# A change to a kernel

A Trainium2 kernel in raw Bass. Each change is traced through the code before it is run; then its result is given, and at the end why.

## The inputs

From the reference program:

~~~python
D_MODEL = 1024
BATCH = 1
SEQ = 512
DEPTH = 2
HEAD_DIM = 64
GRID_W = 64
NA_HEADS = 4
NA_WIN_ROWS = 8
NA_WIN_COLS = 16
DIL_HEADS = 6
DIL_PATTERNS = ((128, 1), (512, 4), (2048, 16))
DIL_Q_BLOCK = 128
CONV_CH = 384
CONV_WIDTH = 31
ROPE_THETA = 10000.0
NORM_EPS = 1e-6
NEG_INF = -1e30
NA_W = NA_HEADS * HEAD_DIM
DIL_W = DIL_HEADS * HEAD_DIM
D_MIX = NA_W + DIL_W + CONV_CH
D_IN = 4 * NA_W + 4 * DIL_W + 3 * CONV_CH
kernel_name = "hybrid_na_dilated_conformer_block"
_drawn_inputs = setup_inputs
def setup_inputs(seed: int = 0) -> dict:
    key = jax.random.key(seed)
    ks = jax.random.split(key, 13)
    f32 = jnp.float32
    x = jax.random.normal(ks[0], (BATCH, SEQ, D_MODEL), f32)
    norm_g = 1.0 + 0.01 * jax.random.normal(ks[1], (DEPTH, D_MODEL), f32)
    w_in = jax.random.normal(ks[2], (DEPTH, D_MODEL, D_IN), f32) * D_MODEL ** -0.5
    na_rpb = 0.02 * jax.random.normal(ks[3], (DEPTH, NA_HEADS, 2 * NA_WIN_ROWS - 1, 2 * NA_WIN_COLS - 1), f32)
    conv_w = jax.random.normal(ks[4], (DEPTH, CONV_WIDTH, CONV_CH), f32) * CONV_WIDTH ** -0.5
    conv_b = 0.01 * jax.random.normal(ks[5], (DEPTH, CONV_CH), f32)
    conv_ln_g = 1.0 + 0.01 * jax.random.normal(ks[6], (DEPTH, CONV_CH), f32)
    conv_ln_b = 0.01 * jax.random.normal(ks[7], (DEPTH, CONV_CH), f32)
    pw_w = jax.random.normal(ks[8], (DEPTH, CONV_CH, CONV_CH), f32) * CONV_CH ** -0.5
    pw_b = 0.01 * jax.random.normal(ks[9], (DEPTH, CONV_CH), f32)
    w_out = jax.random.normal(ks[10], (DEPTH, D_MIX, D_MODEL), f32) * D_MIX ** -0.5
    final_g = 1.0 + 0.01 * jax.random.normal(ks[11], (D_MODEL,), f32)
    return {"x": x, "norm_g": norm_g, "w_in": w_in, "na_rpb": na_rpb, "conv_w": conv_w,
            "conv_b": conv_b, "conv_ln_g": conv_ln_g, "conv_ln_b": conv_ln_b, "pw_w": pw_w,
            "pw_b": pw_b, "w_out": w_out, "final_g": final_g}
def setup_inputs(seed=0):
    import zlib
    import numpy as np
    out = dict(_drawn_inputs(seed))
    spreads = {}
    factors = {'norm_g': 8.0,
     'na_rpb': 8.0,
     'conv_b': 8.0,
     'conv_ln_g': 8.0,
     'conv_ln_b': 8.0,
     'pw_b': 8.0,
     'final_g': 5.652}
    for name, (base, spread) in spreads.items():
        noise = np.random.default_rng([zlib.crc32(name.encode()), seed]).standard_normal(out[name].shape)
        drawn = base * np.exp(spread * noise) if base else spread * noise
        out[name] = __import__('jax').numpy.asarray(drawn.astype(out[name].dtype))
    for name, factor in factors.items():
        out[name] = (out[name] * factor).astype(out[name].dtype)
    return out
~~~

## The kernel

This version passes the check below. Parts that the changes do not touch are left out, as marked.

~~~python
from contextlib import ExitStack
import numpy as np
import concourse.bass as bass
from concourse import mybir
F32 = mybir.dt.float32
F32R = mybir.dt.float32r
ALU = mybir.AluOpType
ACT = mybir.ActivationFunctionType
P = 128
SEQ = 512
D = 1024
DEPTH = 2
GRID_W = 64
ROWS = SEQ // GRID_W
HD = 64
NA_HEADS, DIL_HEADS = 4, 6
WIN_COLS = 16
PATTERNS = ((128, 1), (512, 4), (2048, 16))
CONV_CH = 384
TAPS = 31
HALO = TAPS // 2
EPS = 1e-6
NEG = -1e30
KD = D // P
CT = CONV_CH // P
QT = SEQ // P
IN_TILES = [("cb", 0), ("bq", 0), ("ca", 0), ("bk", 0), ("cb", 1), ("ca", 1), ("bq", 1), ("cb", 2), ("bk", 1),
# ... lines 28 to 32 left out
PART_AT = {"aq": 0, "ak": 256, "av": 512, "ag": 768, "bq": 1024, "bk": 1408, "bv": 1792, "bg": 2176,
           "ca": 2560, "cb": 2944, "cg": 3328}
N_IN = len(IN_TILES)
PRE = 9
N_CH = N_IN + CT + KD
SPL = 5
RAW = 4
AHEAD = SPL - 2
CAST_AHEAD = SPL - 1
RAW_AHEAD = AHEAD + RAW
assert N_CH % SPL == 0
def by_engines(c):
    return c < PRE
PAIRS = 5
DPAIRS = DIL_HEADS // 2
UPP = 8
UNITS = PAIRS * UPP
LAG = 2
PROBS = LAG + 2
SLOTS = UNITS + LAG + 1
DUNITS = DPAIRS * UPP
Y_OF_PAIR = [2, 3, 4, 0, 1]
K_ORDER = [2, 3, 4, 0, 5, 6, 1, 7]
NAW = 32
NA_LO = [0, 8, 24, 32]
NKEY = ROWS * NAW
NEG_TILE = 896
PREP = 8 + CT * TAPS + 4 * CT
P_G, P_W, P_B = 0, 8, 8 + CT * TAPS
P_LG, P_LB, P_PB = P_B + CT, P_B + 2 * CT, P_B + 3 * CT
W0_PARTS = {0: (2, 5), 2: (0, 2), 4: (5, KD)}
W0_DUE = [0, 3, 4, KD]
SQ_BETWEEN = {1: 0, 3: 1, 5: 2}
ADD_BETWEEN = {4: 1, 6: 2}
WARM = 13
COL_HALF, BC_HALF = (3, 2), (4, 3)
X_LATE = 6
Y_BEFORE_W = 6
LN_SUM, LN_MEAN, LN_COL, LN_BC, LN_SILU = 24, 25, 28, 30, 31
def taps_in(c=None, n=None):
    if c is not None:
        if c < IN_TILES.index(("ca", 0)):
            return 0
        return 3 if c < PRE - 1 else 2
    if n in (0, 4):
        return 2
    return 3 if n < 12 or n in (12, 16) else 4
def unit(n):
    return n // UPP, n % 2, (n % UPP) // 2
def build(nc, xT, w_in, w_pw, w_out, prm, gfin, nabias, lncnt, rope, out):
    with ExitStack() as ctx:
        def sb(name, shape, dt=F32):
            return ctx.enter_context(nc.sbuf_tensor(name, shape, dt))
        def bank(name):
            return ctx.enter_context(nc.psum_tensor(name, [P, SEQ], F32))
        def sem(name):
            return ctx.enter_context(nc.semaphore(name))
# ... lines 90 to 107 left out
        prob = sb("prob", [P, PROBS, SEQ])
# ... lines 109 to 117 left out
        ident = sb("ident", [P, P])
# ... lines 119 to 125 left out
        rden = sb("rden", [P, 4])
        col = sb("col", [P, QT])
        rcol = sb("rcol", [P, QT])
        ssum = sb("ssum", [P, 2 * QT])
        part = sb("part", [P, QT])
        nhalf = sb("nhalf", [P, QT])
        acc = [bank("acc0"), bank("acc1")]
        sc = [bank("sc0"), bank("sc1")]
        tp = [bank("tp0"), bank("tp1")]
        ob = bank("ob")
        misc = bank("misc")
        raw_in = [sem(f"raw_in{i}") for i in range(RAW)]
        whi_in = [sem(f"whi_in{i}") for i in range(SPL)]
        wlo_in = [sem(f"wlo_in{i}") for i in range(SPL)]
        neg_ready = sem("neg_ready")
        x_in = [sem(f"x_in{k}") for k in range(KD)]
        const_in = sem("const_in")
        par_in = sem("par_in")
# ... lines 144 to 160 left out
        acc_free = sem("acc_free")
# ... lines 162 to 164 left out
        misc_free = sem("misc_free")
# ... lines 166 to 174 left out
        s_ready = sem("s_ready")
        m_ready = sem("m_ready")
        e_ready = sem("e_ready")
        r_ready = sem("r_ready")
        p_ready = sem("p_ready")
        t_ready = sem("t_ready")
        pt_ready = sem("pt_ready")
        pv_done = sem("pv_done")
        pair_final = sem("pair_final")
# ... lines 184 to 189 left out
        x_turned = sem("x_turned")
        x_back = sem("x_back")
# ... lines 192 to 194 left out
        row_squared = sem("row_squared")
        row_col = sem("row_col")
        row_gained = sem("row_gained")
        res_act = sem("res_act")
        res_dve = sem("res_dve")
        MISC_COL, MISC_BC = 0, 1
        MISC_V = {0: [2], 1: [3], 2: [4], 3: [6, 8], 4: [10, 11]}
        MISC_MEAN, MISC_LCOL, MISC_LBC = 5, 7, 9
        MISC_L = 12
        V_AT = {5: (0, 0), 13: (1, 0), 17: (2, 0), 26: (3, 0), 29: (3, 1), 34: (4, 0), 36: (4, 1)}
        ROPES = 2 * DPAIRS
        ADD_L = (KD - 1) + 2 * (CT - 1)
        LN_ADDS = KD - 1 + CT - 1
        SQ_L = KD + CT
        STEPS = CT * (TAPS + 1)
        ACC0 = N_CH + 2
        def chunk_src(l, c):
            if c < N_IN:
                return w_in[l, c], KD
            if c < N_IN + CT:
                return w_pw[l, c - N_IN], CT
            return w_out[l, c - N_IN - CT], KD
        def landed(l, c):
            return 16 * sum(not by_engines(d % N_CH) for d in range(c % SPL, N_CH * l + c + 1, SPL))
        def nth(l, c):
            return sum(by_engines(d % N_CH) == by_engines(c) for d in range(N_CH * l + c + 1))
        def rows_of(c):
            return CT if N_IN <= c < N_IN + CT else KD
        def follows(l, c):
            l, c = (l, c) if c < N_CH else (l + 1, c - N_CH)
            return (l, c) if l < DEPTH else None
        def gate_at(c):
            return 2 * (c - PRE) + 2
        TH_SEQ = [key for _, _, key in sorted(
            [(LN_SILU + 2 * j, 0, ("ln", j)) for j in range(CT)] +
            [(gate_at(c), 1, t) for c, t in enumerate(IN_TILES) if t[0][1] == "g"])]
        TH_L = len(TH_SEQ)
        Y_OF_GATE = {"ag": 0, "bg": 2, "cg": 5}
        def emptied(l, c):
            return ACC0 + N_CH * l + c + 1
        def x_tile(l, k):
            return emptied(l - 1, N_IN + CT + k)
        def score_at(g, b):
            return 0 if g < DPAIRS else NKEY * (b % 2)
        def bank_of(c):
            return sc[c % 2] if c in (2, 3) else acc[c % 2]
        def v_tile(g):
            return IN_TILES.index(("bv", g) if g < DPAIRS else ("av", g - DPAIRS))
        def rope_of(c):
            kind, j = IN_TILES[c]
            return 2 * j + (kind == "bk") if kind in ("bq", "bk") else None
        def qk_of(c):
            kind, j = IN_TILES[c]
            return (j + (kind[0] == "a") * DPAIRS, kind[1] == "k") if kind[1] in "qk" else None
        def hi_at(c):
            if IN_TILES[c][0][0] == "a":
                return 2 * (c - PRE) + 2
            return 2 * (c - PRE) + (6 if c < PRE else 4)
        HI_AT = {hi_at(c): qk_of(c) for c, t in enumerate(IN_TILES) if t[0][1] in "qk"}
        def sum_at(c):
            return c + (2 if c < PRE else 1)
        SUM_AT = {sum_at(c): c for c, t in enumerate(IN_TILES) if t[0] in ("bq", "bk")}
        def tile_at(n):
            return PRE + n // 2, n % 2 == 1
        ROW_BANKS = [(sc[0], sc[1], acc[0], misc), (tp[0], tp[1], ob, acc[1])]
        ROW_PARTS = [(0, [0]), (0, [1]), (0, [2]), (0, [3]), (1, [0]), (1, [1]), (1, [2, 3])]
        LAST = DEPTH - 1
        OUT0 = N_IN + CT
        ROOTS = 2 * DEPTH
        def row_x(a, half):
            return x[:, KD // 2 * half:KD // 2 * (half + 1), a * P:(a + 1) * P]
        def by_tile(t):
            return t.rearrange("p (k t) -> p k t", t=P)
# ... lines 268 to 270 left out
        def _(sp):
            def load(l, c):
                m = nth(l, c) - 1
                if l and c < RAW:
                    sp.wait_ge(tile_done, N_CH * (l - 1) + N_IN + CT + c + 1)
                elif m == RAW:
                    sp.wait_ge(w0_lo, len(W0_PARTS))
                elif m > RAW:
                    sp.wait_ge(lo_ready, m - RAW)
                sp.dma_start(raw[:, m % RAW, :, :], w_in[l, c]).then_inc(raw_in[m % RAW], 16)
            def load_next(l, c):
                f = follows(l, c + RAW_AHEAD)
                if f is not None and by_engines(f[1]):
                    load(*f)
            def load_first(i):
                part = slice(*W0_PARTS[i])
                sp.dma_start(raw[:, 0, part, :], w_in[0, 0][:, part, :]).then_inc(w0_in[i // 2], 16)
            def swap(l, r):
                sp.wait_ge(acc_free, emptied(l, IN_TILES.index(("bk" if r % 2 else "bq", r // 2))))
                for h in range(4):
                    o = 32 * (h ^ 1)
                    sp.dma_start(zsw[32 * h:32 * h + 32, :], zs[o:o + 32, :]).then_inc(swap_in, 16)
            def load_bias(l, un):
                b = un - DUNITS
                sp.wait_ge(m_ready, UNITS * l + (un - 1 if b >= 2 else DUNITS - 4))
                sp.dma_start(bias[:, b % 2, :], nabias[l, b]).then_inc(bias_in[b % 2], 16)
# ... lines 297 to 335 left out
        def _(pe):
            def products(c, a_hi, a_lo, first=0, end=None, order=None, ready=None, used=None):
                slot, to, K = c % SPL, bank_of(c), rows_of(c)
                end = K if end is None else end
                for i in range(first, end):
                    k = i if order is None else order[i]
                    if ready is not None:
                        pe.wait_ge(ready[0], ready[1] + i + 1)
                    nc.tensor.matmul(to[:, :], w_hi[:, slot, k, :], a_hi[:, k, :], start=i == 0, stop=False)
                    nc.tensor.matmul(to[:, :], w_lo[:, slot, k, :], a_hi[:, k, :], start=False, stop=False)
                    last = nc.tensor.matmul(to[:, :], w_hi[:, slot, k, :], a_lo[:, k, :], start=False, stop=i == K - 1)
                    if i == K - 1:
                        last.then_inc(tile_done, 1)
                    elif used is not None:
                        last.then_inc(used, 1)
            def open_tile(l, c):
                if by_engines(c):
                    pe.wait_ge(lo_ready, nth(l, c) - 1)
                else:
                    pe.wait_ge(wlo_in[(N_CH * l + c) % SPL], landed(l, c))
                if c in (2, 3):
                    if l:
                        pe.wait_ge(m_ready, UNITS * l)
                else:
                    pe.wait_ge(acc_free, emptied(l, c - (4 if c in (4, 5) else 2)))
            def in_tile(l, c, first=0, end=KD, ready=None):
                if first == 0 and (l, c) != (0, 0):
                    open_tile(l, c)
                products(c, act_hi, act_lo, first, end, order=K_ORDER, ready=ready)
            def turn_x(k):
                pe.wait_ge(xlo_ready, KD * DEPTH)
                pe.wait_ge(pt_ready, UNITS * LAST)
                if k >= 2:
                    pe.wait_ge(x_back, k - 1)
                for a in range(QT):
                    last = nc.tensor.transpose(tp[k % 2][:, a * P:(a + 1) * P], x[:, k, a * P:(a + 1) * P], ident[:, :])
                last.then_inc(x_turned, 1)
            def row_products(half, kps):
                if kps[0] == 0 and half == 0:
                    pe.wait_ge(m_ready, UNITS * DEPTH)
                    pe.wait_ge(acc_free, emptied(LAST, N_IN + 1))
                    take_misc(LAST, MISC_V[PAIRS - 1][-1] + 1)
                elif kps[0] == 0:
                    pe.wait_ge(pt_ready, UNITS * DEPTH)
                    pe.wait_ge(pair_final, PAIRS * DEPTH)
                    pe.wait_ge(acc_free, emptied(LAST, N_IN + 2))
                ks = [2 * kp + kk for kp in kps for kk in range(2)]
                for i, a in ([(i, a) for a in range(QT) for i in ks] if ks[-1] == KD - 1 else
                             [(i, a) for i in ks for a in range(QT)]):
                    if half == 0:
                        pe.wait_ge(ylo_ready, KD * LAST + i + 1)
                    c, w = OUT0 + KD // 2 * half + i // 2, slice(QT * (i % 2), QT * (i % 2 + 1))
                    slot = c % SPL
                    if a == 0 and i % 2 == 0:
                        pe.wait_ge(wlo_in[slot], landed(LAST, c))
                    to, rows, k = ROW_BANKS[half][a], slice(a * P, (a + 1) * P), K_ORDER[i]
                    nc.tensor.matmul(to[:, :], act_hi[:, k, rows], w_hi[:, slot, w, :], start=i == 0, stop=False)
                    nc.tensor.matmul(to[:, :], act_hi[:, k, rows], w_lo[:, slot, w, :], start=False, stop=False)
                    last = nc.tensor.matmul(to[:, :], act_lo[:, k, rows], w_hi[:, slot, w, :], start=False,
                                            stop=i == KD - 1)
                    if half and i == KD - 1:
                        last.then_inc(rows_done, 1)
                if not half or ks[-1] < KD - 1:
                    last.then_inc(tile_done, 1)
            def take_misc(l, k):
                pe.wait_ge(misc_free, MISC_L * l + k)
            def norm_col(l, k, adds):
                take_misc(l, k)
                pe.wait_ge(add_done, adds)
                for a in range(QT):
                    last = nc.tensor.matmul(misc[:, a * P:a * P + 1], ssq[:, a * P:(a + 1) * P], ones[:, 0:1],
                                            start=True, stop=True)
                last.then_inc(misc_ready, 1)
            def norm_bc(l, k, roots):
                take_misc(l, k)
                pe.wait_ge(pow_ready, roots)
                for a in range(QT):
                    last = nc.tensor.transpose(misc[:, a * P:(a + 1) * P], rcol[:, a:a + 1].to_broadcast([P, P]),
                                               ident[:, :])
                last.then_inc(misc_ready, 1)
            def scores(l, n):
                g, _, b = unit(n)
                if n % UPP == 0:
                    pe.wait_ge(qlo_ready, PAIRS * l + g + 1)
                    pe.wait_ge(klo_ready, PAIRS * l + g + 1)
                if n:
                    pe.wait_ge(m_ready, UNITS * l + n)
                for b in (range(b, b + 1) if g < DPAIRS else range(b, b + 2)):
                    first, w = (0, SEQ) if g < DPAIRS else (ROWS * NA_LO[b], NKEY)
                    at = score_at(g, b)
                    for i, (q, k) in enumerate(((q_hi, k_hi), (q_lo, k_hi), (q_hi, k_lo))):
                        for h in range(2):
                            own = slice(HD * h, HD * (h + 1))
                            last = nc.tensor.matmul(sc[h][:, at:at + w], q[own, g % 2, b * P:(b + 1) * P],
                                                    k[own, g % 2, first:first + w], start=i == 0, stop=i == 2)
                            if i == 2:
                                last.then_inc(s_ready, 1)
            def turn(l, n):
                g, h, b = unit(n)
                pe.wait_ge(p_ready, UNITS * l + n + 1)
                if n >= 2:
                    pe.wait_ge(pt_ready, UNITS * l + n - 1)
                blocks = QT if g < DPAIRS else NKEY // P
                for k in range(blocks):
                    last = nc.tensor.transpose(tp[n % 2][:, k * P:(k + 1) * P],
                                               prob[:, n % PROBS, k * P:(k + 1) * P], ident[:, :])
                last.then_inc(t_ready, 1)
            def turn_v(l, g, rnd):
                pe.wait_ge(acc_free, emptied(l, v_tile(g)))
                take_misc(l, MISC_V[g][rnd])
                for i in range(QT):
                    if g < DPAIRS:
                        src = vT[:, i * P:(i + 1) * P]
                    else:
                        b, half = divmod(rnd * QT + i, 2)
                        first = ROWS * NA_LO[b] + half * P
                        src = vT[:, first:first + P]
                    last = nc.tensor.transpose(misc[:, i * P:(i + 1) * P], src, ident[:, :])
                last.then_inc(misc_ready, 1)
            def values(l, g):
                pe.wait_ge(pt_ready, UNITS * l + UPP * (g + 1))
                pe.wait_ge(misc_free, MISC_L * l + MISC_V[g][-1] + 1)
                if g >= 1:
                    pe.wait_ge(pair_final, PAIRS * l + g)
                if g < DPAIRS:
                    for k in range(QT):
                        for h in range(2):
                            last = nc.tensor.matmul(ob[HD * h:HD * (h + 1), :], v[:, g % 2, k, HD * h:HD * (h + 1)],
                                                    pT[:, h, k, :], start=k == 0, stop=k == QT - 1)
                else:
                    for b in range(QT):
                        for half in range(2):
                            for h in range(2):
                                last = nc.tensor.matmul(ob[HD * h:HD * (h + 1), b * P:(b + 1) * P],
                                                        v[:, g % 2, 2 * b + half, HD * h:HD * (h + 1)],
                                                        pT[:, h, half, b * P:(b + 1) * P],
                                                        start=half == 0, stop=half == 1)
                last.then_inc(pv_done, 1)
            def ln_mean(l):
                take_misc(l, MISC_MEAN)
                pe.wait_ge(add_done, ADD_L * l + LN_ADDS)
                nc.tensor.matmul(misc[:, :], mean_w[:, :], ssq[:, :], start=True, stop=True).then_inc(misc_ready, 1)
# ... lines 478 to 480 left out
            for l in range(DEPTH):
# ... lines 482 to 492 left out
                    if half == BC_HALF[l]:
                        norm_bc(l, MISC_BC, 2 * l + 1)
                    if l == LAST and half % 2 == 0:
                        turn_x(half // 2 - 1)
                for n in range(SLOTS):
                    if n < UNITS:
                        if n % (2 if n < DUNITS else 4) == 0:
                            scores(l, n)
                        in_tile(l, tile_at(n)[0], n % 2 * KD // 2, (n % 2 + 1) * KD // 2)
                    else:
                        c = N_IN + n - UNITS
                        open_tile(l, c)
                        pe.wait_ge(slo_ready, CT * (l + 1))
# ... lines 506 to 530 left out
        def _(act):
            def negate(l, c):
                K = rows_of(c)
                act.wait_ge(whi_in[c % SPL], landed(l, c))
                nc.scalar.activation(w_lo[:, c % SPL, 0:K, :], w_hi[:, c % SPL, 0:K, :].bitcast(F32), ACT.Copy,
                                     scale=-1.0).then_inc(neg_ready, 1)
            def split_hi(l, c):
                m = nth(l, c) - 1
                if N_CH * l + c >= SPL:
                    act.wait_ge(tile_done, N_CH * l + c - SPL + 1)
                act.wait_ge(raw_in[m % RAW], 16 * (m // RAW + (m % RAW > 0)))
                nc.scalar.activation(w_hi[:, c % SPL, :, :], raw[:, m % RAW, :, :], ACT.Copy).then_inc(hi_ready, 1)
            def split_next(l, c):
                f = follows(l, c + AHEAD)
                if f is not None and (f[0] or f[1] > AHEAD):
                    (split_hi if by_engines(f[1]) else negate)(*f)
            def x_there(l, k):
                if l == 0:
                    act.wait_ge(x_in[k], 16)
                else:
                    act.wait_ge(acc_free, x_tile(l, k))
            def first_squares(i):
                nc.scalar.activation(y[:, i, :], x[:, K_ORDER[i], :], ACT.Square).then_inc(sq_ready, 1)
            def squares(l, i, k):
                x_there(l, k)
                if i >= 2:
                    act.wait_ge(add_done, ADD_L * l + max(1, i - 2))
                nc.scalar.activation(sq[:, i % 2, :], x[:, k, :], ACT.Square)\
                    .then_inc(sq_ready, 1)
            def ln_squares(l, j):
                act.wait_ge(misc_free, MISC_L * l + MISC_MEAN + 1)
                if j >= 2:
                    act.wait_ge(add_done, ADD_L * l + LN_ADDS + 1)
                nc.scalar.activation(sq[:, j % 2, :], y[:, KD - CT + j, :], ACT.Square).then_inc(sq_ready, 1)
            def x_hi(l, i):
                k = K_ORDER[i]
                x_there(l, k)
                if l:
                    if i < KD - 1:
                        act.wait_ge(act_used, (KD - 1) * (l - 1) + i + 1)
                    else:
                        act.wait_ge(tile_done, N_CH * l)
                nc.scalar.activation(act_hi[:, k, :], x[:, k, :], ACT.Copy,
                                     scale=par[:, P_G + k:P_G + k + 1]).then_inc(xhi_ready, 1)
            def tanh(l, key, src):
                i = TH_SEQ.index(key)
                act.wait_ge(th_used, TH_L * l + i)
                nc.scalar.activation(th[:, :], src, ACT.Tanh).then_inc(th_ready, 1)
            def exps(l, n):
                w = SEQ if n < DUNITS else NKEY
                act.wait_ge(m_ready, UNITS * l + n + 1)
                nc.scalar.activation(prob[:, n % PROBS, 0:w], prob[:, n % PROBS, 0:w], ACT.Exp, scale=-1.0,
                                     bias=nmx[:, n % 4:n % 4 + 1],
                                     accum_out=den[:, n % 4:n % 4 + 1]).then_inc(e_ready, 1)
            def qk_split(l, g, is_k):
                if g < DPAIRS:
                    act.wait_ge(zc_ready, ROPES * l + 2 * g + is_k + 1)
                else:
                    act.wait_ge(acc_free, emptied(l, IN_TILES.index(("ak" if is_k else "aq", g - DPAIRS))))
                nc.scalar.activation((k_hi if is_k else q_hi)[:, g % 2, :], zc[:, int(is_k), :], ACT.Copy).then_inc(qk_hi, 1)
            def empty_turn(l, n):
                g, h, b = unit(n)
                act.wait_ge(t_ready, UNITS * l + n + 1)
                if n % UPP == 0 and g:
                    act.wait_ge(pv_done, PAIRS * l + g)
                kk = QT if g < DPAIRS else NKEY // P
                nc.scalar.activation(pT[:, h, 0:kk, b * P:(b + 1) * P],
                                     tp[n % 2][:, 0:kk * P].rearrange("p (k t) -> p k t", t=P),
                                     ACT.Copy).then_inc(pt_ready, 1)
            def y_hi(l, i):
                k = K_ORDER[i]
                if i == 0:
                    act.wait_ge(tile_done, N_CH * l + N_IN)
                if k >= KD - CT:
                    act.wait_ge(acc_free, emptied(l, N_IN + k - (KD - CT)))
                else:
                    act.wait_ge(pair_final, PAIRS * l + Y_OF_PAIR.index(k) + 1)
                nc.scalar.activation(act_hi[:, k, :], y[:, k, :], ACT.Copy).then_inc(yhi_ready, 1)
            def v_out(l, g, rnd):
                if g >= 2:
                    act.wait_ge(pv_done, PAIRS * l + g - 1)
                act.wait_ge(misc_ready, MISC_L * l + MISC_V[g][rnd] + 1)
                nc.scalar.activation(v[:, g % 2, rnd * QT:(rnd + 1) * QT, :],
                                     misc[:, :].rearrange("p (k t) -> p k t", t=P), ACT.Copy).then_inc(misc_free, 1)
            def back(k):
                act.wait_ge(x_turned, k + 1)
                nc.scalar.activation(x[:, k, :], tp[k % 2][:, :], ACT.Copy).then_inc(x_back, 1)
            def row_squares(a, half):
                act.wait_ge(row_ready, QT * half + a + 1)
                nc.scalar.activation(y[:, QT * half + a, :], res[:, 2 * a + half, :], ACT.Square,
                                     accum_out=ssum[:, QT * half + a:QT * half + a + 1]).then_inc(row_squared, 1)
            def row_scaled(a):
                act.wait_ge(row_gained, a + 1)
                act.wait_ge(pow_ready, ROOTS + a + 1)
                nc.scalar.activation(res[:, 2 * a, :], res[:, 2 * a, :], ACT.Copy,
                                     scale=rcol[:, a:a + 1]).then_inc(res_act, 1)
            act.wait_ge(consts, 2)
            nc.scalar.activation(th[:, 0:1], ones[:, 0:1], ACT.Copy).then_inc(tables, 1)
            def first_hi(i):
                part = slice(*W0_PARTS[i])
                act.wait_ge(w0_in[i // 2], 16)
                nc.scalar.activation(w_hi[:, 0, part, :], raw[:, 0, part, :], ACT.Copy).then_inc(w0_hi, 1)
            for l in range(DEPTH):
                act.wait_ge(par_in, 16 * (l + 1))
# ... lines 635 to 650 left out
                for c in range(PRE):
# ... lines 652 to 655 left out
                    if kind == "cb":
                        mid = u[:, j, HALO:HALO + SEQ]
                        act.wait_ge(acc_free, emptied(l, c))
                        nc.scalar.activation(mid, mid, ACT.Tanh).then_inc(cbt_ready, 1)
                    if (gk := HI_AT.get(2 * (c - PRE) + 2)) is not None:
                        qk_split(l, *gk)
                for n in range(SLOTS):
                    if n > LAG:
                        empty_turn(l, n - LAG - 1)
                    if n < UNITS:
                        exps(l, n)
                        if n % 2 == 0:
                            split_next(l, tile_at(n)[0])
                    elif n < SLOTS - 1:
                        split_next(l, N_IN + n - UNITS)
                    if n and n in HI_AT:
                        qk_split(l, *HI_AT[n])
                    if n - 1 in V_AT:
# ... lines 674 to 678 left out
                    if phase == 0 and 0 < j <= CT:
                        j -= 1
                        act.wait_ge(th_used, TH_L * l + TH_SEQ.index(("ln", j)) + 1)
                        nc.scalar.activation(s_hi[:, j, :], y[:, KD - CT + j, :], ACT.Copy).then_inc(shi_ready, 1)
                    j, phase = divmod(n - LN_SILU, 2)
                    if phase == 0 and 0 <= j < CT:
# ... lines 685 to 711 left out
        def _(pool):
            def load_hi(l, c):
                src, K = chunk_src(l, c)
                if N_CH * l + c >= SPL:
                    pool.wait_ge(tile_done, N_CH * l + c - SPL + 1)
                pool.dma_start(w_hi[:, c % SPL, 0:K, :], src).then_inc(whi_in[c % SPL], 16)
            def load_lo(l, c):
                src, K = chunk_src(l, c)
                pool.wait_ge(neg_ready, nth(l, c))
                pool.dma_start(w_lo[:, c % SPL, 0:K, :], src, accum_op=ALU.add).then_inc(wlo_in[c % SPL], 16)
            def hi_next(l, c):
                f = follows(l, c + CAST_AHEAD)
                if f is not None and not by_engines(f[1]):
                    load_hi(*f)
            def lo_next(l, c):
                f = follows(l, c + AHEAD)
                if f is not None and not by_engines(f[1]):
                    load_lo(*f)
            def add_squares(l, k, base=0):
                sqs, adds = (SQ_L * l, ADD_L * l) if base == 0 else (SQ_L * l + KD, ADD_L * l + LN_ADDS)
                pool.wait_ge(sq_ready, sqs + k + 1)
                if k >= 2:
                    pool.wait_ge(add_done, adds + k - 1)
                a = sq[:, 0, :] if k == 1 else ssq[:, :]
                nc.gpsimd.tensor_tensor(ssq[:, :], a, sq[:, k % 2, :], ALU.add).then_inc(add_done, 1)
            def root(l, k):
                pool.wait_ge(misc_free, MISC_L * l + k + 1)
                nc.gpsimd.tensor_tensor(rcol[:, :], col[:, :], nhalf[:, :], ALU.pow).then_inc(pow_ready, 1)
            def norm(l, n):
                w = SEQ if n < DUNITS else NKEY
                pool.wait_ge(r_ready, UNITS * l + n + 1)
                nc.gpsimd.tensor_scalar(prob[:, n % PROBS, 0:w], prob[:, n % PROBS, 0:w], rden[:, n % 4:n % 4 + 1],
                                        1.0, ALU.mult, ALU.mult).then_inc(p_ready, 1)
            def rotate(l, r):
                pool.wait_ge(swap_in, 64 * (ROPES * l + r + 1))
                nc.gpsimd.tensor_tensor(zsw, zsw, cs[:, 1, :], ALU.mult).then_inc(t2_ready, 1)
            nc.gpsimd.memset(ident[:, :], 0.0).then_inc(consts, 1)
            nc.gpsimd.memset(ones[:, :], 1.0).then_inc(consts, 1)
            nc.gpsimd.memset(mean_w[:, :], 1.0 / CONV_CH).then_inc(consts, 1)
            nc.gpsimd.memset(nhalf[:, :], -0.5).then_inc(consts, 1)
            pool.wait_ge(consts, 4)
            nc.gpsimd.affine_select(out=ident[:, :], in_=ident[:, :], compare_op=ALU.not_equal, fill=1.0, base=0,
                                    pattern=[[-1, P]], channel_multiplier=1).then_inc(consts, 1)
            for l in range(DEPTH):
                if l == 0:
                    pool.wait_ge(const_in, 32)
                else:
                    add_squares(l, KD - 1)
                root(l, MISC_COL)
                for c in range(PRE):
                    hi_next(l, c)
                    lo_next(l, c)
                    if c and (r := rope_of(c - 1)) is not None:
                        rotate(l, r)
                for n in range(UNITS + 1):
                    if n:
                        norm(l, n - 1)
                    if n < UNITS and n % 2 == 0:
                        hi_next(l, tile_at(n)[0])
                    if n < UNITS and n % 2 == 1:
                        lo_next(l, tile_at(n)[0])
                    if n % 2 and (r := rope_of(tile_at(n - 2)[0])) is not None:
                        rotate(l, r)
                    if n == LN_SUM:
                        pool.wait_ge(conv_step, STEPS * (l + 1))
                        for j in range(1, CT):
                            a = y[:, KD - CT, :] if j == 1 else ssq[:, :]
                            nc.gpsimd.tensor_tensor(ssq[:, :], a, y[:, KD - CT + j, :], ALU.add).then_inc(add_done, 1)
                            pool.wait_ge(add_done, ADD_L * l + KD - 1 + j)
                    if n == LN_MEAN + 1:
                        for j in range(1, CT):
# ... lines 783 to 795 left out
        def _(dve):
            own = [0]
            def step(ins):
                own[0] += 1
                ins.then_inc(dve_own, 1)
                dve.wait_ge(dve_own, own[0])
            def column(l, k, width):
                dve.wait_ge(misc_ready, MISC_L * l + k + 1)
                sums = misc[:, :].rearrange("p (a t) -> p a t", a=QT)[:, :, 0]
                nc.vector.tensor_scalar(col[:, :], sums, 1.0 / width, EPS, ALU.mult, ALU.add).then_inc(misc_free, 1)
            def take_factor(l):
                dve.wait_ge(misc_ready, MISC_L * l + MISC_BC + 1)
                nc.vector.tensor_copy(rstd[:, :], misc[:, :]).then_inc(misc_free, 1)
                dve.wait_ge(misc_free, MISC_L * l + MISC_BC + 1)
            def scaled(dst, c, factor):
                return nc.vector.scalar_tensor_tensor(out=dst, in0=bank_of(c)[:, :], scalar=factor, in1=rstd[:, :],
                                                      op0=ALU.mult, op1=ALU.mult)
            def scaled_by_column(dst, c, factor):
                def view(a):
                    return a.rearrange("p (r c) -> p r c", c=GRID_W)
                return nc.vector.scalar_tensor_tensor(out=dst.rearrange("p (c r) -> p r c", c=GRID_W),
                                                      in0=view(bank_of(c)[:, :]), scalar=factor, in1=view(rstd[:, :]),
                                                      op0=ALU.mult, op1=ALU.mult)
# ... lines 819 to 845 left out
                    def by_block(a):
                        return a.rearrange("p (r b c) -> p r b c", b=QT, r=ROWS)
# ... lines 848 to 856 left out
            def rotated(l, r):
                dve.wait_ge(t2_ready, ROPES * l + r + 1)
                dve.wait_ge(dve_own, own[0])
                z = zc[:, r % 2, :]
                nc.vector.tensor_tensor(z, z, zsw, ALU.add).then_inc(zc_ready, 1)
            def split_lo(l, g, is_k):
                dve.wait_ge(qk_hi, 2 * (PAIRS * l + g) + is_k + 1)
                lo, hi = (k_lo, k_hi) if is_k else (q_lo, q_hi)
                nc.vector.tensor_tensor(lo[:, g % 2, :], zc[:, int(is_k), :], hi[:, g % 2, :], ALU.subtract)\
                    .then_inc(klo_ready if is_k else qlo_ready, 1)
# ... lines 867 to 883 left out
                    else:
                        a = y[:, KD - CT + j, :]
                        ins = nc.vector.tensor_tensor(a, a, acc2[:, :], ALU.add)
                    ins.then_inc(conv_step, 1)
            def maxima(l, n):
                g, h, b = unit(n)
                dve.wait_ge(s_ready, UNITS * l + (n + 1 if g < DPAIRS else n // 4 * 4 + 3 + h))
                if n >= PROBS:
                    dve.wait_ge(t_ready, UNITS * l + n - PROBS + 1)
                if g < DPAIRS:
                    w, add = SEQ, cnt[:, P * (QT - 1 - b):P * (QT - 1 - b) + SEQ]
                else:
                    w, i = NKEY, n - DUNITS
                    dve.wait_ge(bias_in[i % 2], 16 * (UPP * l + i // 2 + 1))
                    add = bias[:, i % 2, :]
                at = score_at(g, b)
                nc.vector.tensor_tensor_reduce(out=prob[:, n % PROBS, 0:w], in0=sc[n % 2][:, at:at + w], in1=add, scale=-1.0,
                                               scalar=3e38, op0=ALU.add, op1=ALU.min,
                                               accum_out=nmx[:, n % 4:n % 4 + 1]).then_inc(m_ready, 1)
            def reciprocal(l, n):
                dve.wait_ge(e_ready, UNITS * l + n + 1)
                nc.vector.reciprocal(rden[:, n % 4:n % 4 + 1], den[:, n % 4:n % 4 + 1]).then_inc(r_ready, 1)
            def silu(l, key, t):
                dve.wait_ge(th_ready, TH_L * l + TH_SEQ.index(key) + 1)
                nc.vector.scalar_tensor_tensor(out=t, in0=th[:, :], scalar=1.0, in1=t, op0=ALU.add,
                                               op1=ALU.mult).then_inc(th_used, 1)
            def gated(l, g):
                dve.wait_ge(pv_done, PAIRS * l + g + 1)
                gate = ("bg", g) if g < DPAIRS else ("ag", g - DPAIRS)
                dve.wait_ge(th_used, TH_L * l + TH_SEQ.index(gate) + 1)
# ... lines 914 to 921 left out
            def pointwise(l, j):
                dve.wait_ge(tile_done, N_CH * l + N_IN + j + 1)
                dve.wait_ge(th_used, TH_L * l + TH_SEQ.index(("cg", j)) + 1)
                t = y[:, KD - CT + j, :]
                nc.vector.scalar_tensor_tensor(out=t, in0=acc[(N_IN + j) % 2][:, :],
                                               scalar=par[:, P_PB + j:P_PB + j + 1], in1=t, op0=ALU.add,
                                               op1=ALU.mult).then_inc(acc_free, 1)
            def y_lo(l, i):
                k = K_ORDER[i]
                dve.wait_ge(yhi_ready, KD * l + i + 1)
                nc.vector.tensor_tensor(act_lo[:, k, :], y[:, k, :], act_hi[:, k, :], ALU.subtract)\
                    .then_inc(ylo_ready, 1)
            def add_product(l, k):
                c = N_IN + CT + k
                dve.wait_ge(tile_done, N_CH * l + c + 1)
                nc.vector.tensor_tensor(x[:, k, :], x[:, k, :], bank_of(c)[:, :], ALU.add).then_inc(acc_free, 1)
            def add_squares(l, i):
                dve.wait_ge(sq_ready, SQ_L * l + i + 1)
                if i >= 2:
                    dve.wait_ge(add_done, ADD_L * l + i - 1)
                nc.vector.tensor_tensor(ssq[:, :], sq[:, 0, :] if i == 1 else ssq[:, :], sq[:, i % 2, :],
                                        ALU.add).then_inc(add_done, 1)
            def weights_lo(l, c, first, end):
                m = nth(l, c) - 1
                return nc.vector.tensor_tensor(w_lo[:, c % SPL, first:end, :], raw[:, m % RAW, first:end, :],
                                               w_hi[:, c % SPL, first:end, :], ALU.subtract)
            def split_weights(l, c):
                dve.wait_ge(hi_ready, nth(l, c) - 1)
                weights_lo(l, c, 0, KD).then_inc(lo_ready, 1)
            def weights_next(l, c):
                f = follows(l, c + AHEAD)
                if f is not None and by_engines(f[1]) and (f[0] or f[1] > AHEAD):
                    split_weights(*f)
            def first_sums(i):
                dve.wait_ge(sq_ready, i + 1)
                if i > 1:
                    dve.wait_ge(add_done, i - 1)
                nc.vector.tensor_tensor(ssq[:, :], y[:, 0, :] if i == 1 else ssq[:, :], y[:, i, :],
                                        ALU.add).then_inc(add_done, 1)
            def x_lo(l, i):
                k = K_ORDER[i]
                dve.wait_ge(xhi_ready, KD * l + i + 1)
                nc.vector.scalar_tensor_tensor(out=act_lo[:, k, :], in0=x[:, k, :],
                                               scalar=par[:, P_G + k:P_G + k + 1], in1=act_hi[:, k, :],
                                               op0=ALU.mult, op1=ALU.subtract).then_inc(xlo_ready, 1)
# ... lines 967 to 1064 left out
            def row_sum(a, half):
                nc.vector.tensor_tensor(by_tile(res[:, 2 * a + half, :]), by_tile(ROW_BANKS[half][a][:, :]),
                                        row_x(a, half), ALU.add).then_inc(row_ready, 1)
            def row_column(a):
                dve.wait_ge(row_squared, QT + a + 1)
                nc.vector.scalar_tensor_tensor(out=col[:, a:a + 1], in0=ssum[:, QT + a:QT + a + 1], scalar=1.0 / D,
                                               in1=part[:, a:a + 1], op0=ALU.mult, op1=ALU.add).then_inc(row_col, 1)
            def row_out(a):
                dve.wait_ge(pow_ready, ROOTS + a + 1)
                t = res[:, 2 * a + 1, :]
                nc.vector.scalar_tensor_tensor(out=t, in0=t, scalar=rcol[:, a:a + 1], in1=gf[:, D // 2:], op0=ALU.mult,
                                               op1=ALU.mult).then_inc(res_dve, 1)
# ... lines 1077 to 1093 left out
def by_partition(a):
    *lead, r, c = a.shape
    a = a.reshape(*lead, r // P, P, c // P, P)
    n = len(lead)
    return a.transpose(*range(n), n + 2, n + 1, n, n + 3)
def by_rows(a):
    a = a.reshape(KD, P, 2, D // 2)[K_ORDER]
    return a.reshape(KD // 2, 2, P, 2, D // 2).transpose(3, 0, 2, 1, 4).reshape(KD, P, KD, P)
def dil_table():
    diff = np.arange(NEG_TILE)[None, :] - P * (QT - 1) - np.arange(P)[:, None]
    count = np.zeros(diff.shape, np.int64)
    for w, d in PATTERNS:
        count += (np.abs(diff) <= (w // 2) // d * d) & (diff % d == 0)
    return np.where(count > 0, np.log(np.maximum(count, 1)), NEG).astype(np.float32)
def rope_table():
    half = HD // 2
    ang = np.arange(SEQ)[None, :] * 10000.0 ** (-np.arange(half) * 2.0 / HD)[:, None]
    cos, sin = np.cos(ang), np.sin(ang)
    out = np.stack([np.tile(cos, (4, 1)), np.concatenate([-sin, sin, -sin, sin])], 1)
    return np.ascontiguousarray(out.astype(np.float32))
def na_bias(rpb):
# ... lines 1115 to 1125 left out
    L = rpb.shape[0]
    full = full.reshape(L, NA_HEADS // 2, 2, QT, P, NKEY).transpose(0, 1, 3, 2, 4, 5)
    return np.ascontiguousarray(full.reshape(L, 2 * UPP, P, NKEY))
def kernel(x, norm_g, w_in, na_rpb, conv_w, conv_b, conv_ln_g, conv_ln_b, pw_w, pw_b, w_out, final_g):
# ... lines 1130 to 1133 left out
    def tiles(a):
        return a.reshape(DEPTH, -1, P).transpose(0, 2, 1)
# ... lines 1136 to 1150 left out
    aps = [nc.dram_tensor(k, a.shape, mybir.dt.from_np(a.dtype), kind="ExternalInput").ap() for k, a in arrays.items()]
    aps.append(nc.dram_tensor("out", (QT, P, D), F32, kind="ExternalOutput").ap())
# ... lines 1153 to 1156 left out
~~~

## The check

Each version is built for the chip and then run in the instruction-level simulator with its race detector on. The run must end, and the outputs must be finite and agree with the reference within bounds. A version can fail by a data race, a semaphore race, a deadlock, NaN or inf, wrong values, a read of memory that it has not written, or a refusal by the build. The simulator fills memory that was never written with NaN and refuses most reads of bytes that still belong to an earlier tile. The race detector takes semaphore waits and drains, with what follows from them, as order. Queue order serves between TensorE's matmuls and transposes, except in the row-tile case below; on another engine it does not order a compute instruction's write after an earlier compute instruction's read, whatever the distance. It also counts as data races, when nothing orders them, two engines on one PSUM bank and 32-partition quadrant, reads included; two matmuls from different row tiles of one tiling mode into one bank and quadrant; and two Pool instructions in which different Q7 cores both read or both write the same 16 partitions, the cores being counted from each operand's start partition. A wait on an engine's compute instruction covers its earlier compute instructions. Most reads of SBUF or PSUM bytes last written under another tensor's name are refused, padding included.

## Change 1, to the kernel above

~~~diff
--- before.py
+++ after.py
@@ -130,10 +130,10 @@
         part = sb("part", [P, QT])
         nhalf = sb("nhalf", [P, QT])
         acc = [bank("acc0"), bank("acc1")]
-        sc = [bank("sc0"), bank("sc1")]
-        tp = [bank("tp0"), bank("tp1")]
-        ob = bank("ob")
+        sc = [bank(f"sc{i}") for i in range(4)]
+        tp = bank("tp")
         misc = bank("misc")
+        ob = misc
         raw_in = [sem(f"raw_in{i}") for i in range(RAW)]
         whi_in = [sem(f"whi_in{i}") for i in range(SPL)]
         wlo_in = [sem(f"wlo_in{i}") for i in range(SPL)]
@@ -198,10 +198,12 @@
         res_act = sem("res_act")
         res_dve = sem("res_dve")
         MISC_COL, MISC_BC = 0, 1
-        MISC_V = {0: [2], 1: [3], 2: [4], 3: [6, 8], 4: [10, 11]}
-        MISC_MEAN, MISC_LCOL, MISC_LBC = 5, 7, 9
+        MISC_V = {0: [2], 1: [3], 2: [4], 3: [5, 6], 4: [10, 11]}
+        MISC_MEAN, MISC_LCOL, MISC_LBC = 7, 8, 9
         MISC_L = 12
-        V_AT = {5: (0, 0), 13: (1, 0), 17: (2, 0), 26: (3, 0), 29: (3, 1), 34: (4, 0), 36: (4, 1)}
+        V_AT = {5: (0, 0), 13: (1, 0), 20: (2, 0), 22: (3, 0), 23: (3, 1), 32: (4, 0), 33: (4, 1)}
+        PAIRS_BEFORE = [0] * 3 + [1] + [2] * 4 + [3] * 4
+        USES_BEFORE = [3, 4, 8, 12, 12]
         ROPES = 2 * DPAIRS
         ADD_L = (KD - 1) + 2 * (CT - 1)
         LN_ADDS = KD - 1 + CT - 1
@@ -234,8 +236,6 @@
             return ACC0 + N_CH * l + c + 1
         def x_tile(l, k):
             return emptied(l - 1, N_IN + CT + k)
-        def score_at(g, b):
-            return 0 if g < DPAIRS else NKEY * (b % 2)
         def bank_of(c):
             return sc[c % 2] if c in (2, 3) else acc[c % 2]
         def v_tile(g):
@@ -256,7 +256,7 @@
         SUM_AT = {sum_at(c): c for c, t in enumerate(IN_TILES) if t[0] in ("bq", "bk")}
         def tile_at(n):
             return PRE + n // 2, n % 2 == 1
-        ROW_BANKS = [(sc[0], sc[1], acc[0], misc), (tp[0], tp[1], ob, acc[1])]
+        ROW_BANKS = [tuple(sc), (acc[0], acc[1], tp, misc)]
         ROW_PARTS = [(0, [0]), (0, [1]), (0, [2]), (0, [3]), (1, [0]), (1, [1]), (1, [2, 3])]
         LAST = DEPTH - 1
         OUT0 = N_IN + CT
@@ -364,17 +364,15 @@
                 products(c, act_hi, act_lo, first, end, order=K_ORDER, ready=ready)
             def turn_x(k):
                 pe.wait_ge(xlo_ready, KD * DEPTH)
-                pe.wait_ge(pt_ready, UNITS * LAST)
+                pe.wait_ge(m_ready, UNITS * LAST)
                 if k >= 2:
                     pe.wait_ge(x_back, k - 1)
                 for a in range(QT):
-                    last = nc.tensor.transpose(tp[k % 2][:, a * P:(a + 1) * P], x[:, k, a * P:(a + 1) * P], ident[:, :])
+                    last = nc.tensor.transpose(sc[2 + k % 2][:, a * P:(a + 1) * P], x[:, k, a * P:(a + 1) * P], ident[:, :])
                 last.then_inc(x_turned, 1)
             def row_products(half, kps):
                 if kps[0] == 0 and half == 0:
                     pe.wait_ge(m_ready, UNITS * DEPTH)
-                    pe.wait_ge(acc_free, emptied(LAST, N_IN + 1))
-                    take_misc(LAST, MISC_V[PAIRS - 1][-1] + 1)
                 elif kps[0] == 0:
                     pe.wait_ge(pt_ready, UNITS * DEPTH)
                     pe.wait_ge(pair_final, PAIRS * DEPTH)
@@ -399,6 +397,8 @@
                     last.then_inc(tile_done, 1)
             def take_misc(l, k):
                 pe.wait_ge(misc_free, MISC_L * l + k)
+                if PAIRS * l + PAIRS_BEFORE[k]:
+                    pe.wait_ge(pair_final, PAIRS * l + PAIRS_BEFORE[k])
             def norm_col(l, k, adds):
                 take_misc(l, k)
                 pe.wait_ge(add_done, adds)
@@ -420,24 +420,23 @@
                     pe.wait_ge(klo_ready, PAIRS * l + g + 1)
                 if n:
                     pe.wait_ge(m_ready, UNITS * l + n)
-                for b in (range(b, b + 1) if g < DPAIRS else range(b, b + 2)):
+                for b in range(b, b + 2):
                     first, w = (0, SEQ) if g < DPAIRS else (ROWS * NA_LO[b], NKEY)
-                    at = score_at(g, b)
                     for i, (q, k) in enumerate(((q_hi, k_hi), (q_lo, k_hi), (q_hi, k_lo))):
                         for h in range(2):
                             own = slice(HD * h, HD * (h + 1))
-                            last = nc.tensor.matmul(sc[h][:, at:at + w], q[own, g % 2, b * P:(b + 1) * P],
+                            last = nc.tensor.matmul(sc[2 * (b % 2) + h][:, 0:w], q[own, g % 2, b * P:(b + 1) * P],
                                                     k[own, g % 2, first:first + w], start=i == 0, stop=i == 2)
                             if i == 2:
                                 last.then_inc(s_ready, 1)
             def turn(l, n):
                 g, h, b = unit(n)
                 pe.wait_ge(p_ready, UNITS * l + n + 1)
-                if n >= 2:
-                    pe.wait_ge(pt_ready, UNITS * l + n - 1)
+                if UNITS * l + n:
+                    pe.wait_ge(pt_ready, UNITS * l + n)
                 blocks = QT if g < DPAIRS else NKEY // P
                 for k in range(blocks):
-                    last = nc.tensor.transpose(tp[n % 2][:, k * P:(k + 1) * P],
+                    last = nc.tensor.transpose(tp[:, k * P:(k + 1) * P],
                                                prob[:, n % PROBS, k * P:(k + 1) * P], ident[:, :])
                 last.then_inc(t_ready, 1)
             def turn_v(l, g, rnd):
@@ -454,7 +453,7 @@
                 last.then_inc(misc_ready, 1)
             def values(l, g):
                 pe.wait_ge(pt_ready, UNITS * l + UPP * (g + 1))
-                pe.wait_ge(misc_free, MISC_L * l + MISC_V[g][-1] + 1)
+                pe.wait_ge(misc_free, MISC_L * l + USES_BEFORE[g])
                 if g >= 1:
                     pe.wait_ge(pair_final, PAIRS * l + g)
                 if g < DPAIRS:
@@ -496,7 +495,7 @@
                         turn_x(half // 2 - 1)
                 for n in range(SLOTS):
                     if n < UNITS:
-                        if n % (2 if n < DUNITS else 4) == 0:
+                        if n % 4 == 0:
                             scores(l, n)
                         in_tile(l, tile_at(n)[0], n % 2 * KD // 2, (n % 2 + 1) * KD // 2)
                     else:
@@ -582,6 +581,11 @@
                 nc.scalar.activation(prob[:, n % PROBS, 0:w], prob[:, n % PROBS, 0:w], ACT.Exp, scale=-1.0,
                                      bias=nmx[:, n % 4:n % 4 + 1],
                                      accum_out=den[:, n % 4:n % 4 + 1]).then_inc(e_ready, 1)
+            def norm(l, n):
+                w = SEQ if n < DUNITS else NKEY
+                act.wait_ge(r_ready, UNITS * l + n + 1)
+                nc.scalar.activation(prob[:, n % PROBS, 0:w], prob[:, n % PROBS, 0:w], ACT.Copy,
+                                     scale=rden[:, n % 4:n % 4 + 1]).then_inc(p_ready, 1)
             def qk_split(l, g, is_k):
                 if g < DPAIRS:
                     act.wait_ge(zc_ready, ROPES * l + 2 * g + is_k + 1)
@@ -595,7 +599,7 @@
                     act.wait_ge(pv_done, PAIRS * l + g)
                 kk = QT if g < DPAIRS else NKEY // P
                 nc.scalar.activation(pT[:, h, 0:kk, b * P:(b + 1) * P],
-                                     tp[n % 2][:, 0:kk * P].rearrange("p (k t) -> p k t", t=P),
+                                     tp[:, 0:kk * P].rearrange("p (k t) -> p k t", t=P),
                                      ACT.Copy).then_inc(pt_ready, 1)
             def y_hi(l, i):
                 k = K_ORDER[i]
@@ -614,7 +618,7 @@
                                      misc[:, :].rearrange("p (k t) -> p k t", t=P), ACT.Copy).then_inc(misc_free, 1)
             def back(k):
                 act.wait_ge(x_turned, k + 1)
-                nc.scalar.activation(x[:, k, :], tp[k % 2][:, :], ACT.Copy).then_inc(x_back, 1)
+                nc.scalar.activation(x[:, k, :], sc[2 + k % 2][:, :], ACT.Copy).then_inc(x_back, 1)
             def row_squares(a, half):
                 act.wait_ge(row_ready, QT * half + a + 1)
                 nc.scalar.activation(y[:, QT * half + a, :], res[:, 2 * a + half, :], ACT.Square,
@@ -664,6 +668,9 @@
                         empty_turn(l, n - LAG - 1)
                     if n < UNITS:
                         exps(l, n)
+                    if 0 < n <= UNITS:
+                        norm(l, n - 1)
+                    if n < UNITS:
                         if n % 2 == 0:
                             split_next(l, tile_at(n)[0])
                     elif n < SLOTS - 1:
@@ -737,11 +744,6 @@
             def root(l, k):
                 pool.wait_ge(misc_free, MISC_L * l + k + 1)
                 nc.gpsimd.tensor_tensor(rcol[:, :], col[:, :], nhalf[:, :], ALU.pow).then_inc(pow_ready, 1)
-            def norm(l, n):
-                w = SEQ if n < DUNITS else NKEY
-                pool.wait_ge(r_ready, UNITS * l + n + 1)
-                nc.gpsimd.tensor_scalar(prob[:, n % PROBS, 0:w], prob[:, n % PROBS, 0:w], rden[:, n % 4:n % 4 + 1],
-                                        1.0, ALU.mult, ALU.mult).then_inc(p_ready, 1)
             def rotate(l, r):
                 pool.wait_ge(swap_in, 64 * (ROPES * l + r + 1))
                 nc.gpsimd.tensor_tensor(zsw, zsw, cs[:, 1, :], ALU.mult).then_inc(t2_ready, 1)
@@ -764,8 +766,6 @@
                     if c and (r := rope_of(c - 1)) is not None:
                         rotate(l, r)
                 for n in range(UNITS + 1):
-                    if n:
-                        norm(l, n - 1)
                     if n < UNITS and n % 2 == 0:
                         hi_next(l, tile_at(n)[0])
                     if n < UNITS and n % 2 == 1:
@@ -887,7 +887,7 @@
                     ins.then_inc(conv_step, 1)
             def maxima(l, n):
                 g, h, b = unit(n)
-                dve.wait_ge(s_ready, UNITS * l + (n + 1 if g < DPAIRS else n // 4 * 4 + 3 + h))
+                dve.wait_ge(s_ready, UNITS * l + n + 1)
                 if n >= PROBS:
                     dve.wait_ge(t_ready, UNITS * l + n - PROBS + 1)
                 if g < DPAIRS:
@@ -896,8 +896,7 @@
                     w, i = NKEY, n - DUNITS
                     dve.wait_ge(bias_in[i % 2], 16 * (UPP * l + i // 2 + 1))
                     add = bias[:, i % 2, :]
-                at = score_at(g, b)
-                nc.vector.tensor_tensor_reduce(out=prob[:, n % PROBS, 0:w], in0=sc[n % 2][:, at:at + w], in1=add, scale=-1.0,
+                nc.vector.tensor_tensor_reduce(out=prob[:, n % PROBS, 0:w], in0=sc[n % 4][:, 0:w], in1=add, scale=-1.0,
                                                scalar=3e38, op0=ALU.add, op1=ALU.min,
                                                accum_out=nmx[:, n % 4:n % 4 + 1]).then_inc(m_ready, 1)
             def reciprocal(l, n):
~~~

### Trace

1. The diff, hunk by hunk.
 - Banks: `sc` grows to four, `tp` shrinks to one, and `ob = misc`. The total is 2+4+1+1 = 8 banks.
 - MISC tables: V3 becomes uses 5 and 6, MEAN 7, LCOL 8; `V_AT` moves; `PAIRS_BEFORE` and `USES_BEFORE` are new.
 - `score_at` is removed, and `ROW_BANKS` becomes all of `sc`, then acc0, acc1, tp, misc.
 - `turn_x`/`back`: from `tp[k % 2]` to `sc[2 + k % 2]`, with the wait on `pt_ready` replaced by `m_ready`.
 - `row_products`: two waits dropped. `take_misc`: a `pair_final` wait added.
 - `scores`: four units per call, banks `sc[2*(b%2)+h]`. `turn`/`empty_turn`: one `tp`.
 - `values`: waits on `USES_BEFORE`.
 - `norm`: moves from Pool to ACT.
 - `maxima`: waits `s_ready` n+1 and reads `sc[n % 4]`.

2. Scores against maxima. For n=0 the call emits (b0,h0), (b0,h1), (b1,h0), (b1,h1) into sc0..sc3, each incrementing `s_ready`. `unit(n)` gives h=n%2 and b=(n%8)//2, so n%4 equals 2*(b%2)+h. Unit 1 waits for 2 and unit 3 for 4. Unit 24 (pair 3) again starts a group, with width 256 at column 0. `scores` always feeds each bank from one row tile h, so its two row tiles never meet in a bank. Indices and counts agree. Reuse inside a layer is covered by `pe.wait_ge(m_ready, UNITS * l + n)` at n=4, 8 and so on.

3. Single `tp`. `turn(l, n)` waits `pt_ready` ≥ 40l+n, so unit n-1 has been emptied. Can this cycle with ACT? In slot n PE turns n-2, needing `empty_turn(n-3)`, which opens ACT slot n; ACT slot n-1 before it needs `m_ready` n and `r_ready` n-1. `maxima(n-1)` needs `t_ready` n-4, that is `turn(n-5)` from PE slot n-3. Every dependency points backwards; no cycle appears in the printed lines.

4. `norm` on ACT. Slot n issues `exps(n)` then `norm(n-1)`, which waits `r_ready` n, from `reciprocal(n-1)`, itself behind `e_ready` n. The read-after-write of `prob` on ACT therefore runs through a semaphore. `rden[n%4]` is rewritten by `reciprocal(n+4)` after `e_ready` n+5, an ACT instruction issued after `norm(n)`, so the read is covered. Copy with a [P,1] scale into SBUF is legal on ScalarE, as `row_scaled` has the same form. `maxima(n+4)` is held by `t_ready` from `turn(n)`, which waited `p_ready`.

5. Pool without `norm`. Its remaining work waits for itself: `load_hi` on `tile_done`, `load_lo` on `neg_ready`, `rotate` on `swap_in`, the LN sum on `conv_step`. `rcol` is rewritten behind `misc_free` of LCOL, later than the factor use. Nothing printed depended on the removed waits.

6. Shared `misc`/`ob`. Unit 8g+7 is turned in slot 8g+9 and emptied in slot 8g+10, so values(g) fall near slots 10, 18, 26, 34 and 42. The use order is 0,1,2 (slot 5), values(0), 3 (13), values(1), 4 (20), 5 and 6 (22, 23), 7 (25), values(2), 8 (28), 9 (30), 10 and 11 (32, 33), values(3), values(4). `USES_BEFORE = [3,4,8,12,12]` matches, and so does `PAIRS_BEFORE`: use 3 after one pair, uses 4-7 after two, 8-11 after three. Layer 1 use 0 waits `pair_final` ≥ 5. The exact `values` call lines and `gated` are partly left out.

7. `V_AT` against tile order. `turn_v(3,0)` moves from slot 26 to 22 and needs `av0` already emptied; the tail of `IN_TILES` and `empty_tile` are left out, so a stall there is neither shown nor excluded. `v` reuse is sound: `v_out(3)` waits for two `pv_done`, and values(1) lies near slot 18.

8. Row products. Half 0 uses all `sc` behind `m_ready` 80; half 1 uses acc0 and acc1 behind `emptied(LAST, N_IN+2)`, tp behind `pt_ready` 80 and misc behind `pair_final` 10. The two dropped waits belonged to acc0 and misc, which have left half 0. That closes.

9. `turn_x`/`back` in the last layer. `turn_x(half // 2 - 1)` runs at even halves, giving k=0 at half 2 up to k=7 at half 16, the first half of tile 8. Entry: `m_ready` 40 covers layer 0's DVE reads of sc2 and sc3. Inside: k≥2 waits `x_back` k-1, so k=7 proves only `back(0)`..`back(5)`. Who proves `back(6)` (reads sc2) and `back(7)` (reads sc3) before the next writers? The next writer is `scores(1, 0)` in slot 0, which writes sc2 and sc3 for b=1.

10. Its waits: n=0, so `if n:` skips `m_ready`; there remain `qlo_ready` 6 and `klo_ready` 6. These come from DVE `split_lo`, which waits `qk_hi` from ACT `qk_split(1, 0, ...)`. For bq0 (c=1), hi_at is 2*(1-9)+6 = -10, run by ACT at c=3; for bk0 (c=3) it is -6, run at c=5. `back(7)` needs `x_turned` 8, which PE raises only during tile 8. So the `qk_hi` increments precede `back(7)` on ACT's queue, unless ACT held c=5 until tile 8; its `split_next` at c=5 supplies tile 8's weights, which makes that implausible.

11. Could another PE wait cover it? Half 17 calls `in_tile` with first=4, so no `open_tile`. Tile 8's `open_tile` ran before `turn_x(7)` was issued, hence before `back(7)` could start. Slot 0's in_tile comes after `scores`. The ACT `back` call site and some PE and DVE lines are left out; a wait there on `x_back` ahead of `scores(1, 0)` would have had no reason with `tp`, because `turn(1,0)` waited on `p_ready`, downstream of ACT's exps, which follows the backs.

12. Consequence: matmuls of `scores(1,0)` may overwrite sc3 (and sc2) while ACT still copies from it. Queue order on PE says nothing about ACT. The Trainium skill's PSUM page states that a TensorE write and a ScalarE read on one bank and quadrant at once collide, and that hardware does not arbitrate. Favourable timing would not supply the missing order.

13. Weighing. The bank rotation, single `tp`, ACT normalization and shared `misc` close on printed waits; `V_AT` carries an unseen deadlock risk. The strongest fault is the unguarded reuse of sc2/sc3 from `back(6)`/`back(7)` by `scores(LAST, 0)`. The forecast is a data race on PSUM at the start of the last layer's units.

Verdict before the run: it fails with a data race (chance of passing: 14 in 100).

### Result

The version failed with a data race.

~~~text
PsumBankConflict: PSUM bank conflict (core 0): PE WRITE(sc2) and the earlier Activation READ(sc2) both use PSUM bank 4, partitions 0-31, and nothing orders them: the earlier instruction is Activation instruction #262 and engine PE is only synchronized with Activation instructions through #260.
Prior Instruction I-3915 : ACT Activation wait:S[x_turned]>=7 out=[dt.float32@x_set+3072:[[4096, 128], [1, 512]]] in=[dt.float32@sc2_set:[[512, 128], [1, 512]], 0, 1, 0] func=ActivationFunctionType.Copy  update:S[x_back]++1
Current Instruction I-2079 :  PE Matmult out=[dt.float32@sc2_set:[[512, 128], [1, 512]]] in=[dt.float32r@k_hi_set:[[1024, 64], [1, 512]], dt.float32r@q_hi_set+128:[[1024, 64], [1, 128]]] start_tensor_calc=True stop_tensor_calc=False tile_size=(64, 128) tile_position=(0, 0) 
~~~

## Trying a fix

Step 12 found this. Activation #262, waiting `x_turned` 7, is `back(6)`; the PE write into `sc2` is `scores(LAST, 0)`, with PE synchronized only through #260. A repair can make PE wait for `x_back` at `KD`, covering `back(7)` on `sc3` too, before those scores.

~~~diff
--- before.py
+++ after.py
@@ -419,4 +419,6 @@
                     pe.wait_ge(qlo_ready, PAIRS * l + g + 1)
                     pe.wait_ge(klo_ready, PAIRS * l + g + 1)
+                if l == LAST and n == 0:
+                    pe.wait_ge(x_back, KD)
                 if n:
                     pe.wait_ge(m_ready, UNITS * l + n)
~~~

The eight calls of `back` raise `x_back` to exactly 8, so the wait puts both remaining reads before the matmuls into `sc2` and `sc3`. A deadlock would need `back(7)` to stand behind `exps(LAST, 0)` on ACT, which is unlikely, since all turns are issued by tile 8. The run had already reached the last layer's scores, which lowers the risk from `V_AT`; the row products remain untested. Chance of passing: 85 in 100.

The patched version passed the check.

The run confirms that the `x_back` wait closes the race and that no deadlock or second fault hid behind it; the patched version was not run on a chip. The patch cures the fault. It also holds the b=0 matmuls into `sc0` and `sc1`, which no copy reads, so their overlap with the last copies is given up; a wait before the b=1 matmuls would suffice. The count of eight calls rested on the left-out call site of `back`.

## Why change 1 failed

The deciding rule is the checker's: two engines on one PSUM bank and quadrant need an order between them, reads included. The Trainium skill's PSUM page agrees: a TensorE write meeting a ScalarE read in one bank and quadrant collides without arbitration.

Before the change the copies read the two `tp` banks, whose next writers, `turn(1, 0)` and `turn(1, 1)`, waited on `p_ready`, downstream of exps likely issued after the copies.

On a chip. The run could take wrong data or error 1004 whenever the two overlap; how often they would is not run.

The trace in hindsight. The forecast was right. Step 9 decided it, by counting that `x_back` 6 leaves `back(6)` and `back(7)` unproved; steps 10 and 11 found no other printed wait that covers them. Steps 9, 10 and 12 hold.

Steps 3 and 6 rested on unprinted `turn` and `values` call sites. Steps 9 to 11 rested partly on unprinted lines of the half loop and the `back` call site; the run confirms the missing order. Step 7's doubt about a `V_AT` stall is settled for the simulator: the patched version keeps the same table and ends. The shared `misc`/`ob`, the single `tp` and `norm` on ACT also stand in that version and pass.

To carry over. When a buffer's use moves to another PSUM bank, find the new bank's next writer and check that its waits reach the last reader, including the final two turns of a two-bank rotation, where the in-loop wait stops short.
